# A change to a kernel

A Trainium2 kernel in raw Bass. Each change is traced through the code before it is run; then its result is given, and at the end why.

## The inputs

From the reference program:

~~~python
D_MODEL = 1024
BATCH = 1
SEQ = 256
DEPTH = 1
MIX_WIDTH = D_MODEL
N_MLSTM_HEADS = 4
MLSTM_HEAD_DIM = 128
MLSTM_WIDTH = N_MLSTM_HEADS * MLSTM_HEAD_DIM
N_SB_HEADS = 8
SB_HEAD_DIM = 64
SB_WIDTH = N_SB_HEADS * SB_HEAD_DIM
CONV_WIDTH = 4
MLSTM_CHUNK = 128
SB_BLOCK = 128
PROJ_WIDTH = 4 * MLSTM_WIDTH + 2 * N_MLSTM_HEADS + 3 * SB_WIDTH
PROJ_SPLITS = (2 * MLSTM_WIDTH, 3 * MLSTM_WIDTH, 4 * MLSTM_WIDTH,
               4 * MLSTM_WIDTH + N_MLSTM_HEADS, 4 * MLSTM_WIDTH + 2 * N_MLSTM_HEADS)
MEM_TOKENS = 256
N_XATTN_HEADS = 4
XATTN_HEAD_DIM = D_MODEL // N_XATTN_HEADS
PEER_HEADS = 8
PEER_N_KEYS = 128
PEER_N_EXPERTS = PEER_N_KEYS * PEER_N_KEYS
PEER_TOPK = 16
PEER_QUERY_DIM = 256
PEER_HALF = PEER_QUERY_DIM // 2
PEER_CHUNK = 128
EPS = 1e-6
DEPTH_2 = 2
N_META = 16
D_CONV = 512
CONV_A_WIDTH = 3
DN_HEADS = 4
DN_HEAD_DIM = 128
DN_DIM = DN_HEADS * DN_HEAD_DIM
DN_CONV_WIDTH = 4
DN_CHUNK = 64
D_MIX = D_CONV + DN_DIM
SWA_HEADS = 16
SWA_KV_HEADS = 4
def setup_inputs(seed=0):
    out = dict(first_inputs(seed))
    for name, value in second_inputs(seed + 1).items():
        if name != "x":
            out[name + "_2"] = value
    return out
def setup_inputs(seed=0):
    import zlib
    import numpy as np
    out = dict(_drawn_inputs(seed))
    spreads = {}
    factors = {'conv_b': 2.932,
     'igate_b': 64.0,
     'mlstm_norm_g': 3.519,
     'sb_norm_g': 3.438,
     'xattn_norm_g': 8.0,
     'mem_norm_g': 8.0,
     'ffn_norm_g': 7.608,
     'dn_norm_w_2': 3.315,
     'swa_q_norm_w_2': 8.0,
     'swa_k_norm_w_2': 8.0,
     'swa_sinks_2': 8.0}
    for name, (base, spread) in spreads.items():
        noise = np.random.default_rng([zlib.crc32(name.encode()), seed]).standard_normal(out[name].shape)
        drawn = base * np.exp(spread * noise) if base else spread * noise
        out[name] = __import__('jax').numpy.asarray(drawn.astype(out[name].dtype))
    for name, factor in factors.items():
        out[name] = (out[name] * factor).astype(out[name].dtype)
    return out
~~~

## The kernel

This version passes the check below. Parts that the changes do not touch are left out, as marked.

~~~python
from contextlib import ExitStack
import numpy as np
import concourse.bass as bass
from concourse import mybir
F32 = mybir.dt.float32
F32R = mybir.dt.float32r
U32 = mybir.dt.uint32
ALU = mybir.AluOpType
ACT = mybir.ActivationFunctionType
AX = mybir.AxisListType
P = 128
T1 = 256
T2 = 272
# ... lines 14 to 32 left out
    at, out = 0, {}
# ... lines 34 to 66 left out
        self.sems, self.marks, self.ends, self.e, self.sem, self.final = sems, {}, {}, None, None, False
# ... lines 68 to 71 left out
    def up(self, *key):
        assert self.marks.get(key, (self.sem,))[0] is self.sem
        self.n += 1
        self.marks[key] = (self.sem, self.n)
        self.ends[self.name] = (self.sem, self.n)
        return self.sem, 1
    def at(self, *key):
        return self.marks[key] if self.final else self.marks.get(key, (self.sem, 0))
    def now(self):
        return self.sem, self.n
    def end(self, name):
        return self.ends.get(name, (self.sem, 0)) if self.final else (self.sem, 0)
    def wait_ge(self, sem, value):
        if value and self.passed.get(sem.name, 0) < value:
            self.passed[sem.name] = value
            self.e.wait_ge(sem, value)
# ... lines 88 to 204 left out
def build(nc, d):
    top = ExitStack()
    with top:
        def sbuf(ctx, name, shape, dt=F32):
            return ctx.enter_context(nc.sbuf_tensor(name, shape, dt))
        def sem(name):
            return top.enter_context(nc.semaphore(name))
        T = Lane({s: sem(f"tensor_{s}") for s in STAGES})
        V = Lane({s: sem(f"vector_{s}") for s in STAGES})
        A = Lane({s: sem(f"scalar_{s}") for s in STAGES})
        G = Lane({s: sem(f"gpsimd_{s}") for s in STAGES})
        S = Lane({})
# ... lines 217 to 228 left out
        B = [top.enter_context(nc.psum_tensor(f"bank{i}", [P, 512], F32)) for i in range(8)]
# ... lines 230 to 232 left out
        with ExitStack() as ph:
            gains = [sbuf(ph, f"row{q}", [P, NC, T1]) for q in range(2)]
# ... lines 235 to 246 left out
        with ExitStack() as ph:
            vtok = sbuf(ph, "vtok", [P, 2, 512])
            og = sbuf(ph, "og", [P, 4, T1])
            qs = sbuf(ph, "qs", [P, 4, T1])
            ks = sbuf(ph, "ks", [P, 4, T1])
# ... lines 252 to 258 stand in the diff
        with ExitStack() as ph:
            qT = sbuf(ph, "qT", [P, 8, T1])
            O = [[sbuf(ph, f"o0{q}", [P, NC, P], F32R) for q in range(2)]]
# ... lines 262 to 266 left out
        with ExitStack() as ph:
# ... lines 268 to 272 left out
            with ExitStack() as two:
                O.append([sbuf(two, f"o1{q}", [P, NC, P], F32R) for q in range(2)])
# ... lines 275 to 302 left out
        with ExitStack() as ph:
            ain = sbuf(ph, "ain", [P, 2, 2 + T2])
            cva = sbuf(ph, "cva", [P, 2, T2])
            qkv = sbuf(ph, "qkv", [P, 12, T2])
# ... lines 307 to 318 stand in the diff
                                   for name, dims, sq in (("AT", [4], True), ("QKD", [4], True),
                                                          ("Qm", [2, 4], True), ("XX", [2, 4], True),
# ... lines 321 to 346 left out
        s_con = sem("con_loaded")
# ... lines 348 to 353 left out
        def C(name, lo=0, hi=None):
            at, n = CCOL[name]
            return con[:, at + lo:at + (n if hi is None else hi)]
# ... lines 357 to 359 left out
        ident = C("ident")
        eps = C("eps")
        SINK = vec[:, VCOL["sinks"][0]:VCOL["sinks"][0] + 16]
# ... lines 363 to 368 stand in the diff
                                 stop=(stop and k == len(pairs) - 1), skip_group_check=True)
            return ins
        def tr(out, in_, n):
            return T.e.transpose(out, in_, ident[0:n, 0:n])
        def copyA(out, in_):
            return A.e.activation(out, in_, ACT.Copy, bias=0.0, scale=1.0)
        def act(out, in_, func, bias=0.0, scale=1.0, accum=None):
            if accum is None:
                return A.e.activation(out, in_, func, bias=bias, scale=scale)
            return A.e.activation(out, in_, func, bias=bias, scale=scale, accum_out=accum)
        def stt(out, a, s, b, op0, op1):
            return V.e.scalar_tensor_tensor(out=out, in0=a, scalar=s, in1=b, op0=op0, op1=op1)
        def ts(out, a, s1, op0, s2=None, op1=None):
            if op1 is None:
                return V.e.tensor_scalar(out, a, s1, None, op0)
            return V.e.tensor_scalar(out, a, s1, s2, op0, op1)
# ... lines 385 to 416 left out
        def split_vector(n):
            w = slab(n)
            V.wait_ge(*A.at("whi", n))
            V.e.tensor_tensor(low(n), w, high(n).bitcast(F32), ALU.subtract).then_inc(*V.up("wlo", n))
# ... lines 421 to 424 left out
        def split_half_vector(i):
            hs = slice(1024 * i, 1024 * i + 1024)
            V.wait_ge(*A.at("whi", 0, i))
            V.e.tensor_tensor(low(0)[:, hs], slab(0)[:, hs], high(0)[:, hs].bitcast(F32), ALU.subtract).then_inc(*V.up("wlo", 0, i))
# ... lines 429 to 487 left out
        def proj_tok(name, i, j, lhs, block, last, ready):
# ... lines 489 to 498 left out
            if last:
                T.marks["slab", n] = T.now()
        def gain_scalar(key, src, g, width, hi, c):
            act(hi[:, c, 0:width], src[:, c, 0:width], ACT.Copy, scale=vcol(g, c)).then_inc(*A.up(key, "hi", c))
        def square_scalar(key, src, width, c, sq=sqT):
            act(sq[:, c, 0:width], src[:, c, 0:width], ACT.Square).then_inc(*A.up(key, "sq", c))
        def root_scalar(key, width, bank, rs=rsb):
            A.wait_ge(*T.at(key, "sum"))
            act(rs[:, 0:width], bank[:, 0:width], ACT.Sqrt, bias=eps).then_inc(*A.up(key, "root"))
        def gain_vector(key, src, g, width, split, c):
            hi, lo = split
            V.wait_ge(*A.at(key, "hi", c))
            stt(lo[:, c, 0:width], src[:, c, 0:width], vcol(g, c), hi[:, c, 0:width].bitcast(F32),
                ALU.mult, ALU.subtract).then_inc(*V.up(key, "lo", c))
        def norm_of_vector(key, width, rs=rsb):
            V.wait_ge(*A.at(key, "root"))
            V.e.reciprocal(rs[:, 0:width], rs[:, 0:width]).then_inc(*V.up(key, "rs"))
# ... lines 516 to 520 left out
        def squares_gpsimd(key, width, sq=sqT):
# ... lines 522 to 527 left out
        def sum_tensor(key, width, bank, sq=sqT):
            T.wait_ge(*G.at(key, "acc"))
            mm(bank[:, 0:width], [(C("o1024"), sq[:, 0, 0:width])]).then_inc(*T.up(key, "sum"))
        def columns_tensor(key, blocks, bank, rs=rsb):
            T.wait_ge(*V.at(key, "rs"))
            for n, (s, ln) in enumerate(blocks):
                ins = mm(bank[0:ln, 300 + n:301 + n], [(rs[0:1, s:s + ln], C("ones")[0:1, 0:1])])
            ins.then_inc(*T.up(key, "col"))
        def scaled_vector(to, bank, key, width, rs=rsb, np_=P):
            V.wait_ge(*V.at(key, "rs"))
            return V.e.tensor_tensor(to, bank, rs[0:np_, 0:width], ALU.mult)
        def gate_pair(g, c):
            return g[:, :, :, :].rearrange("p a c h -> p (a c h)")[:, 4 * c:4 * c + 36]
        def by_gate(x):
            return x.unsqueeze(1).unsqueeze(3).to_broadcast([P, 2, 8, 4])
# ... lines 543 to 549 stand in the diff
        def lstm_bufs(h):
            ea, ex = (t384[2 * h], t384[2 * h + 1]) if h < 3 else after_conv
# ... lines 552 to 555 left out
        def mix1_sync():
# ... lines 557 to 565 left out
            S.e.dma_start(con[:, HEAD:NCON], d["con"][:, HEAD:NCON]).then_inc(s_con, 16)
            S.e.dma_start(gates2[:, :, :, :], d["gates2"][:, :, :, :]).then_inc(s_con, 16)
# ... lines 568 to 570 left out
        def mix1_tensor():
# ... lines 572 to 601 left out
            T.wait_ge(*V.at("mrow"))
            T.wait_ge(s_con, 32)
# ... lines 604 to 625 left out
        def mlstm_tensor(h, s):
            ea, ex, b0, b1 = lstm_bufs(h)
            if s == 0:
# ... lines 629 to 631 left out
                    T.wait_ge(*V.at("ev", "w_in", 1, 1))
                if h == 2:
# ... lines 634 to 640 stand in the diff
                if h == 0:
                    T.wait_ge(*V.at("ccol"))
# ... lines 643 to 646 left out
            elif s == 7:
# ... lines 648 to 652 left out
                mm(None, [(vtok[:, 0, hc], ea[:, 0:T1], b0[:, 0:T1]), (vtok[:, 1, hc], ea[:, T1:384], b0[:, P:T1])])
                mm(None, [(C("ones"), ea[:, 0:T1], b0[:, T1:512]), (C("ones"), ea[:, T1:384], b0[:, T1 + P:512])]).then_inc(*T.up("lN", h))
            elif s == 14:
                T.wait_ge(*A.at("lsq", h))
                mm(b1[:, 0:T1], [(C("o128"), ea[:, 0:T1])]).then_inc(*T.up("lR", h))
        def mlstm_vector(h, s):
            ea, ex, b0, b1 = lstm_bufs(h)
            e0 = ex[:, 0:T1]
            if s == 2:
                V.wait_ge(*T.at("mb", h))
                V.wait_ge(*V.at("ccol"))
                V.wait_ge(*A.at("qk", 7))
                stt(ea[:, 0:T1], b0[:, 0:T1], ccol[:, 0, h:h + 1], NMI[:, 0:T1], ALU.add, ALU.add).then_inc(*V.up("t0", h))
            elif s == 3:
                stt(ea[:, T1:384], b0[:, P:T1], ccol[:, 1, h:h + 1], NMI[:, T1:384], ALU.add, ALU.add).then_inc(*V.up("t1", h))
# ... lines 668 to 671 left out
            elif s == 8:
                V.wait_ge(*T.at("lN", h))
                V.wait_ge(*A.at("tx", h))
                V.e.tensor_tensor(e0, b0[:, T1:512], e0, ALU.max).then_inc(*V.up("m0", h))
            elif s == 9:
                V.wait_ge(*V.at("m0", h))
                stt(e0, b0[:, T1:512], -1.0, e0, ALU.mult, ALU.max).then_inc(*V.up("m1", h))
            elif s == 10:
                V.wait_ge(*V.at("m1", h))
                V.e.reciprocal(e0, e0).then_inc(*V.up("m2", h))
# ... lines 682 to 685 left out
            elif s == 12:
                V.wait_ge(*V.at("m3", h))
                V.e.tensor_tensor(e0, b0[:, 0:T1], e0, ALU.mult).then_inc(*V.up("num", h))
            elif s == 16:
                V.wait_ge(*A.at("lroot", h))
                V.e.reciprocal(ea[:, 0:T1], ea[:, 0:T1]).then_inc(*V.up("rroot", h))
                V.wait_ge(*V.now())
                stt(mixed[:, h, :], e0, vcol("ml_g", h), ea[:, 0:T1], ALU.mult, ALU.mult).then_inc(*V.up("mix", h))
        def mlstm_scalar(h, s):
            ea, ex, b0, b1 = lstm_bufs(h)
# ... lines 696 to 698 left out
            elif s == 5:
                A.wait_ge(*V.at("t1", h))
                act(ex[:, 0:T1], b0[:, T1:2 * T1], ACT.Exp).then_inc(*A.up("tx", h))
# ... lines 702 to 704 left out
            elif s == 15:
                A.wait_ge(*T.at("lR", h))
                act(ea[:, 0:T1], b1[:, 0:T1], ACT.Sqrt, bias=eps).then_inc(*A.up("lroot", h))
        def stick_tensor(h, s):
            a, z, b, p, lo, hi = stick_bufs(h)
            if s == 0:
# ... lines 711 to 723 left out
                mm(b[:, T1:384], [(ks[lo:hi, p, P:T1], qs[lo:hi, p, P:T1])]).then_inc(*T.up("sS", h))
            elif s == 6:
                T.wait_ge(*V.at("sp", h))
                mm(None, [(C("ltri"), a[:, 0:T1], b[:, 0:T1]), (C("ones"), a[:, T1:384], b[:, P:T1])])
                mm(b[:, T1:384], [(C("ltri"), a[:, T1:384])]).then_inc(*T.up("sC", h))
# ... lines 729 to 734 left out
            elif s == 13 and h % 2:
                T.wait_ge(*A.at("ssq", h))
                mm(b[:, 0:T1], [(C("bd64"), z[:, 0:T1])]).then_inc(*T.up("sR", h))
        def stick_vector(h, s):
            a, z, b, p, lo, hi = stick_bufs(h)
# ... lines 740 to 756 left out
            elif s == 7:
                V.wait_ge(*T.at("sC", h))
                V.e.tensor_tensor(a[:, :], z[:, :], b[:, 0:384], ALU.subtract).then_inc(*V.up("sz", h))
            elif s == 15 and h % 2:
                V.wait_ge(*A.at("sroot", h))
                V.wait_ge(*T.at("lS", p))
                V.e.reciprocal(z[:, 0:T1], z[:, 0:T1]).then_inc(*V.up("sroot", h))
                V.wait_ge(*V.now())
                stt(mixed[:, 4 + p, :], qs[:, p, :], vcol("sb_g", p), z[:, 0:T1], ALU.mult, ALU.mult).then_inc(*V.up("mix", 4 + p))
        def stick_scalar(h, s):
            a, z, b, p, lo, hi = stick_bufs(h)
            if s == 3:
                A.wait_ge(*V.at("za", h))
                act(a[:, :], a[:, :], ACT.Exp, scale=-1.0).then_inc(*A.up("se", h))
            elif s == 4:
                A.wait_ge(*A.at("se", h))
                act(a[:, :], a[:, :], ACT.Ln, bias=1.0).then_inc(*A.up("sln", h))
# ... lines 774 to 776 left out
            elif s == 10:
                A.wait_ge(*T.at("sO", h))
                copyA(qs[lo:hi, p, :], b[lo:hi, 0:T1]).then_inc(*A.up("so", h))
# ... lines 780 to 784 left out
            elif s == 14 and h % 2:
                A.wait_ge(*T.at("sR", h))
                act(z[:, 0:T1], b[:, 0:T1], ACT.Sqrt, bias=eps).then_inc(*A.up("sroot", h))
# ... lines 788 to 805 left out
        def tap1_scalar(c):
# ... lines 807 to 811 left out
            act(cacc[:, k, :], pre[:, k, 3:3 + T1], ACT.Copy, scale=vcol("conv_w", 4 * c + 3)).then_inc(*A.up("tap1", c))
        def silu1_scalar(c):
            A.wait_ge(*V.at("cv", c, 2))
            act(qk[:, c, :], cacc[:, c % 2, :], ACT.Silu, bias=vcol("conv_b", c)).then_inc(*A.up("qk", c))
# ... lines 816 to 821 left out
        def values1_scalar(i):
            A.wait_ge(*V.at("n1", "col"))
            for j in range(2):
                A.wait_ge(*T.at("pj", "w_in", i, j))
                act(vtok[:, j, (i - 4) * 256:(i - 4) * 256 + 256], pbank("w_in", i, j)[:, 0:256], ACT.Copy,
                    scale=rcol[:, j:j + 1]).then_inc(*A.up("ev", "w_in", i, j))
# ... lines 828 to 834 left out
        def mix1_vector():
# ... lines 836 to 859 left out
            V.e.tensor_tensor(tmp, b[32:36, 0:T1], rsb[32:36, 0:T1], ALU.mult).then_inc(*V.up("gate_raw", 1))
            V.wait_ge(*V.now())
            ts(li, li, vcol("ib", 0, 4), ALU.add).then_inc(*V.up("gate_rows", 0))
            ts(tmp, tmp, vcol("fb", 0, 4), ALU.add).then_inc(*V.up("gate_rows", 1))
            V.wait_ge(*V.now())
            stt(MR, tmp, -1.0, tmp, ALU.mult, ALU.max).then_inc(*V.up("fabs"))
# ... lines 866 to 877 left out
            ts(lf, tmp, -1.0, ALU.mult, s2=0.0, op1=ALU.max).then_inc(*V.up("fneg"))
            V.wait_ge(*V.now())
            V.e.tensor_tensor(lf, lf, MR, ALU.add).then_inc(*V.up("lf"))
            V.wait_ge(*V.now())
            V.wait_ge(s_con, 32)
            V.e.tensor_tensor_scan(Bc, one1, lf, 0.0, ALU.mult, ALU.subtract).then_inc(*V.up("Bc"))
            V.wait_ge(*V.now())
            V.e.tensor_tensor(cc, li, Bc, ALU.subtract).then_inc(*V.up("cc"))
            V.wait_ge(*V.at("cc"))
# ... lines 887 to 895 stand in the diff
            V.e.tensor_copy(ccol[:, :, :].rearrange("p a b -> p (a b)"), B[3][:, 0:8]).then_inc(*V.up("ccol"))
            for x in MIX:
# ... lines 898 to 918 left out
                if name == "w_in" and i < 12:
                    V.wait_ge(*T.at("pj", name, i, j))
                    to = (qs if i < 10 else ks)[:, 2 * (i % 2) + j, :]
                    scaled_vector(to, pbank(name, i, j)[:, 0:T1], "n1", T1).then_inc(*V.up("ev", name, i, j))
# ... lines 923 to 925 left out
        def mix1_scalar():
# ... lines 927 to 950 left out
            act(MR, MR, ACT.Exp, scale=-1.0).then_inc(*A.up("fexp"))
            A.wait_ge(*A.now())
            act(MR, MR, ACT.Ln, bias=1.0).then_inc(*A.up("fln"))
# ... lines 954 to 966 left out
            for x in MIX:
# ... lines 968 to 990 left out
                if name == "w_in" and i > 11:
                    A.wait_ge(*T.at("pj", name, i, j))
                    act(vs[:, j, (i - 12) * 256:(i - 12) * 256 + 256], pbank(name, i, j)[:, 0:256], ACT.Copy,
                        scale=rcol[:, j:j + 1]).then_inc(*A.up("ev", name, i, j))
                elif name == "wkv" and i > 3:
                    A.wait_ge(*V.at("nm", "col"))
                    A.wait_ge(*T.at("pj", name, i, j))
                    act(vtm[:, j, (i - 4) * 256:(i - 4) * 256 + 256], pbank(name, i, j)[:, 0:256], ACT.Copy,
# ... lines 999 to 1006 stand in the diff
        UWAS = {(0, 1): ("xl", 0, 0), (1, 1): ("xl", 1, 0), (2, 1): ("ev", "wq", 3, 0), (3, 1): ("ev", "wq", 3, 1)}
# ... lines 1008 to 1031 left out
        def unit_vector(h, n, s):
# ... lines 1033 to 1037 left out
            elif s == 2:
                V.wait_ge(*V.at("xm", h, n))
                ts(q[:, 1:2], q[:, 0:1], -1.0 / 16.0, ALU.mult).then_inc(*V.up("xn", h, n))
            elif s == 4:
                V.wait_ge(*A.at("xe", h, n))
                V.e.reciprocal(q[:, 3:4], q[:, 2:3]).then_inc(*V.up("xr", h, n))
            elif s == 5:
                V.wait_ge(*V.at("xr", h, n))
                e = eb[h + 4 * n]
                ts(e[:, :], e[:, :], q[:, 3:4], ALU.mult).then_inc(*V.up("xp", h, n))
# ... lines 1048 to 1050 left out
            elif s == 10:
                V.wait_ge(*A.at("xh", h, n))
                hi, lo = O[n]
                cs = slice(2 * h, 2 * h + 2)
                V.e.tensor_tensor(lo[:, cs, :], b[:, 0:T1].rearrange("p (a t) -> p a t", a=2), hi[:, cs, :].bitcast(F32),
                                  ALU.subtract).then_inc(*V.up("xl", h, n))
        def unit_scalar(h, n, s):
            b = B[UBANK[h, n]]
            if s == 3:
                q = xst[:, 2 * h + n, :]
                A.wait_ge(*V.at("xn", h, n))
                act(eb[h + 4 * n][:, :], b[:, 0:T1], ACT.Exp, bias=q[:, 1:2], scale=1.0 / 16.0, accum=q[:, 2:3]).then_inc(*A.up("xe", h, n))
# ... lines 1063 to 1067 left out
        def xat_tensor_item(x):
# ... lines 1069 to 1073 left out
            elif what == "nxs":
                T.wait_ge(*G.at("nx", "acc"))
                mm(B[2][:, 0:T1], [(C("o1024"), sqT[:, 0, 0:T1])]).then_inc(*T.up("nx", "sum"))
# ... lines 1077 to 1134 left out
        def xat_vector_item(x):
            what = x[0]
            if what == "mixp":
                c = x[1]
                V.wait_ge(*A.at("mixhi", c))
                V.e.tensor_tensor(MM[1][:, c, :], mixed[:, c, :], MM[0][:, c, :].bitcast(F32), ALU.subtract).then_inc(*V.up("mixlo", c))
# ... lines 1141 to 1155 left out
            elif what == "xg":
# ... lines 1157 to 1164 left out
                to = htok[:, n, half * 512:half * 512 + 512]
# ... lines 1166 to 1471 left out
        def peer_scalar_item(x):
            if x[0] == "parts":
                ahead(N_PQ + x[1], split_scalar)
            elif x[0] == "scp":
                h = x[1]
                A.wait_ge(*T.at("sc", h))
                for n in range(2):
                    act(sc[:, n, 2 * h:2 * h + 2, :].rearrange("p a b -> p (a b)"), B[2 + h % 2][:, n * 256:n * 256 + 256],
                        ACT.Copy, scale=rcol[:, n:n + 1]).then_inc(*A.up("sc", n, h))
# ... lines 1481 to 1489 left out
            elif x[0] == "v":
# ... lines 1491 to 1495 left out
                act(a_, a_, ACT.Gelu, scale=rcol[:, n:n + 1]).then_inc(*A.up("gelu", q))
                A.wait_ge(*A.at("gelu", q))
                A.wait_ge(*V.at("gat", n, e_ // 16))
                act(a_, a_, ACT.Copy, scale=gat[:, n, e_ // 16, e_ % 16:e_ % 16 + 1]).then_inc(*A.up("act", q))
# ... lines 1500 to 1502 left out
                act(dg[q % NDG][:, :], ident, ACT.Copy, scale=acts[:, n, e_:e_ + 1]).then_inc(*A.up("diag", q))
# ... lines 1504 to 1604 left out
        def fin_vector():
            V.stage("fin")
            for c in range(NC):
                V.wait_ge(*A.at("an0", "hi", c))
                stt(HH[1][:, c, 144:T2], XR[:, c, P:T1], gfa[:, c:c + 1], HH[0][:, c, 144:T2].bitcast(F32),
                    ALU.mult, ALU.subtract).then_inc(*V.up("an0", "lo", c))
# ... lines 1611 to 1613 left out
        def fin_scalar():
            A.stage("fin")
            for half in range(2):
                A.wait_ge(*V.at("peer_x", 1, half))
                for c in range(4 * half, 4 * half + 4):
                    act(HH[0][:, c, 144:T2], XR[:, c, P:T1], ACT.Copy, scale=gfa[:, c:c + 1]).then_inc(*A.up("an0", "hi", c))
# ... lines 1620 to 1625 left out
            act(rsb[:, 16:T2], B[3][:, 16:T2], ACT.Sqrt, bias=gfa[:, 8:9]).then_inc(*A.up("an0", "root_x"))
            act(rsb[:, 0:16], B[3][:, 0:16], ACT.Sqrt, bias=eps).then_inc(*A.up("an0", "root"))
            act(rsf, B[2][:, 16:T2], ACT.Sqrt, bias=eps).then_inc(*A.up("nf", "root"))
# ... lines 1629 to 1631 left out
        NL = [[i for i, q in enumerate(LEVELS) if q < ln] for _, ln in CHUNKS]
        CSTEPS = [9 + 4 * (len(x) - 1) for x in NL]
# ... lines 1634 to 1639 stand in the diff
        CBANK = [(B[6], B[7]), (B[2], B[3]), (B[4], B[5])]
        RBANK = [(None, B[3], B[4], B[5]), (B[6], B[7], B[2], B[3]), (B[4], B[5], None, B[6])]
# ... lines 1642 to 1653 left out
        def an_sums_tensor():
            T.wait_ge(*A.at("an0", "sq", 1))
            mm(B[2][:, 144:T2], [(C("o1024"), SQL[:, c, :]) for c in range(NC)])
            mm(B[3][:, 144:T2], [(gf2(c), SQL[:, c, :]) for c in range(NC)]).then_inc(*T.up("an0", "sum"))
        def mix2_tensor():
# ... lines 1659 to 1670 left out
            for x in MIX2:
# ... lines 1672 to 1677 left out
                elif x[0] == "dcols":
                    T.wait_ge(*V.at("decay", 2))
                    T.wait_ge(*A.at("nf", "root"))
                    for ci, (s, ln) in enumerate(CHUNKS):
                        ins = mm(B[3][0:ln, 4 * ci:4 * ci + 4], [(bd[:, s:s + ln], ident[0:4, 0:4])])
# ... lines 1683 to 1692 left out
        def out2_tensor(i, j):
# ... lines 1694 to 1702 left out
            if j == 3:
                T.marks["slab", n] = T.now()
# ... lines 1705 to 1712 left out
        def part2_vector(c):
            V.wait_ge(*A.at("m2hi", c))
            V.e.tensor_tensor(HH[1][:, c, :], sqT[:, c, :], HH[0][:, c, :].bitcast(F32), ALU.subtract).then_inc(*V.up("m2lo", c))
        def delta_tensor(what, h, s):
            if what == "unit":
                q, sq = h, (bbt, kbe)[h]
                bs, bb = B[2 + 3 * q], (B[3 + 3 * q], B[4 + 3 * q])
                if s == 1:
                    T.wait_ge(*A.at("nf", "root"))
                    T.wait_ge(*A.at("usq", q, 3))
                    mm(bs[0:4, 0:T2], [(C("selc", 4 * k, 4 * k + 4), sq[:, k, :]) for k in range(4)]).then_inc(*T.up("usum", q))
                elif 4 <= s <= 7:
                    k = s - 4
                    if k == 0:
                        T.wait_ge(*V.at("urs", q))
                        T.wait_ge(*V.at("dcols", 2))
                        T.wait_ge(*V.at("dtb"))
# ... lines 1730 to 1763 stand in the diff
                    x = qkv[:, base + k, :]
                    stt(x, x, float(128 ** -0.5) if q == 0 else 1.0, B[3 + 3 * q + k % 2][:, 0:T2], ALU.mult, ALU.mult).then_inc(*V.up("unit", q, k))
            elif what == "be" and s == 1:
                b = B[(6, 7, 2, 3)[h]][:, 0:T2]
                V.wait_ge(*T.at("be", h))
                V.wait_ge(*V.at("unit", 1, h))
                V.e.tensor_tensor(kbt[:, h, :], qkv[:, 4 + h, :], b, ALU.mult).then_inc(*V.up("tk", h))
                V.wait_ge(*A.at("qkv", 8 + h))
                v_ = qkv[:, 8 + h, :]
# ... lines 1773 to 1779 stand in the diff
                o_ = kbt[:, k, :]
                stt(o_, o_, vcol("dn_g", 0), B[2 + k][:, 0:T2], ALU.mult, ALU.mult).then_inc(*V.up("on", k))
# ... lines 1782 to 1784 left out
        def delta_scalar(what, h, s):
            if what == "unit":
                q = h
                if s == 0 and q == 1:
                    unit_squares(1)
# ... lines 1790 to 1796 stand in the diff
                A.wait_ge(*T.at("usum", 0))
                copyA(bbt[:, h, :], b).then_inc(*A.up("tb", h))
                act(ebT[:, h, :], b, ACT.Exp).then_inc(*A.up("tx2", h))
            elif what == "out" and s == 0:
                A.wait_ge(*A.at("o", 2))
# ... lines 1802 to 1808 stand in the diff
            Q4, X4, Y4 = Qm[ci], XX[ci], Yb[ci]
            X, XT = X4[:, 0, :, :], X4[:, 1, :, :]
            def at(b, h):
                return b[0:ln, h * ln:h * ln + ln]
            if s == 1:
                T.wait_ge(*V.at("tv", 3))
                T.wait_ge(*A.at("tx2", 3))
                for h in range(4):
                    ins = mm(at(b0, h), [(qkv[:, 4 + h, w], kbt[:, h, w])])
# ... lines 1818 to 1822 left out
            elif s == 5:
                T.wait_ge(*V.at("XT", ci, 0))
                if ci:
                    for h in range(4):
                        for r in HALVES:
                            ins = mm(b0[r, 64 * h:64 * h + 64], [(XT[r, h, 0:64], ident[r, r])])
                else:
                    for h in range(4):
                        ins = tr(at(b0, h), XT[:, h, :], ln)
                ins.then_inc(*T.up("trX", ci))
            elif ci and 7 <= s < CSTEPS[ci] - 6:
# ... lines 1834 to 1841 left out
                elif k == 2:
                    T.wait_ge(*A.at("Y", ci, l))
                    for h in range(4):
                        for r in HALVES:
                            ins = mm(b0[r, 64 * h:64 * h + 64], [(Y4[r, h, 0:64], XT[r, h, 0:64])])
# ... lines 1847 to 1889 left out
        def chunk_vector(ci, s):
# ... lines 1891 to 1894 left out
            if s == 0:
                for h in range(4):
                    V.wait_ge(*A.at("tb", h))
                    stt(A4[:, h, :], bbt[0:ln, h, w], cols[0:ln, ci, 0, h:h + 1], NMI[0:ln, 0:ln], ALU.subtract, ALU.add).then_inc(*V.up("dm", ci, h))
            elif s == 1 and ci < 2:
                V.e.tensor_tensor(el[0:ln, ci, 0, :], bbt[0:ln, :, s0 + ln - 1], cols[0:ln, ci, 0, :], ALU.subtract).then_inc(*V.up("el", ci))
            elif s == 3:
# ... lines 1902 to 1904 left out
                if ci:
                    for i, r in enumerate(HALVES):
                        V.e.tensor_tensor(X[r, :, 64:P], heads(b0, ln)[r, :, r], A4[r, :, r], ALU.mult).then_inc(*V.up("td", ci, i))
                    up, lo = HALVES
                    V.wait_ge(*V.at("tqk", ci))
                    V.e.tensor_tensor(A4[up, :, lo], heads(b0, ln)[up, :, lo], A4[up, :, lo], ALU.mult).then_inc(*V.up("ta", ci))
                else:
                    V.wait_ge(*V.now())
                    V.e.tensor_tensor(A4[:, :, :], heads(b0, ln), A4[:, :, :], ALU.mult).then_inc(*V.up("ta", ci))
            elif s == 4 and ci:
# ... lines 1915 to 1917 left out
                V.e.tensor_tensor(XT[:, :, 0:64], wide(C("id64")), Q4[:, 0, :, 0:64], ALU.subtract).then_inc(*V.up("XT", ci, 0))
            elif s == 4:
# ... lines 1920 to 1922 left out
                V.e.tensor_tensor(XT, wide(ident[0:ln, 0:ln]), Q4[:, 0, :, :], ALU.subtract).then_inc(*V.up("XT", ci, 0))
            elif 7 <= s < CSTEPS[ci] - 2:
                l, k = 1 + (s - 7) // 4, (s - 7) % 4
                if k == 3 and ci and l == 6:
                    V.wait_ge(*T.at("YX", ci, 6))
                    ts(XT[HALVES[0], :, 64:P], packed(b0)[HALVES[0], :, :], -1.0, ALU.mult).then_inc(*V.up("XT", ci, 6))
                elif k == 3 and ci:
                    V.wait_ge(*T.at("XY", ci, l))
                    V.e.tensor_tensor(X[:, :, 0:64], X[:, :, 0:64], packed(b1), ALU.subtract).then_inc(*V.up("X", ci, l))
                    V.e.tensor_tensor(XT[:, :, 0:64], XT[:, :, 0:64], packed(b0), ALU.subtract).then_inc(*V.up("XT", ci, l))
                elif k == 3:
                    V.wait_ge(*T.at("YX", ci, l))
                    if l + 1 in NL[ci]:
                        V.wait_ge(*T.at("XY", ci, l))
                        V.e.tensor_tensor(X, X, heads(b1, ln), ALU.subtract).then_inc(*V.up("X", ci, l))
                    V.e.tensor_tensor(XT, XT, heads(b0, ln), ALU.subtract).then_inc(*V.up("XT", ci, l))
# ... lines 1939 to 1945 left out
        def chunk_scalar(ci, s):
# ... lines 1947 to 1953 left out
            elif s == 6:
                A.wait_ge(*T.at("trX", ci))
                if ci:
                    copyA(XX[ci][:, 0, :, 0:64], packed(b0)).then_inc(*A.up("X", ci))
                else:
                    copyA(XX[ci][:, 0, :, :], heads(b0, ln)).then_inc(*A.up("X", ci))
# ... lines 1960 to 2077 left out
        def tap2_scalar(i, j):
# ... lines 2079 to 2083 left out
            act(cacc2[:, k, :], pre2[:, k, 3:3 + T2], ACT.Copy, scale=vcol("dn_conv", 4 * c + 3)).then_inc(*A.up("tap2", c))
# ... lines 2085 to 2087 left out
        def side2_vector(i, j):
# ... lines 2089 to 2100 left out
            else:
# ... lines 2102 to 2108 left out
                elif part == 1:
# ... lines 2110 to 2112 left out
                    ts(cva[:, k, :], ain[:, k, 2:2 + T2], vcol("conv_a", 3 * c + 2), ALU.mult).then_inc(*V.up("ca0", c))
# ... lines 2114 to 2141 left out
        def mix2_vector():
# ... lines 2143 to 2155 left out
            V.wait_ge(*G.at("rows_zero"))
            scaled_vector(be, B[6][0:4, 0:T2], "an0", T2, np_=4).then_inc(*V.up("be_raw"))
            V.e.tensor_tensor(tmp2, B[6][32:36, 0:T2], rsb[32:36, 0:T2], ALU.mult).then_inc(*V.up("dt_raw"))
            V.wait_ge(*V.now())
            ts(tmp2, tmp2, vcol("dtb", 0, 4), ALU.add).then_inc(*V.up("dtb"))
            V.wait_ge(*V.now())
            stt(gg, tmp2, -1.0, tmp2, ALU.mult, ALU.max).then_inc(*V.up("dabs"))
# ... lines 2163 to 2215 left out
        def decay_vector():
            V.wait_ge(*A.at("dln"))
            stt(sp_, tmp2, 0.0, gg, ALU.max, ALU.add).then_inc(*V.up("dsp"))
            V.wait_ge(*V.now())
            V.wait_ge(*A.at("alog"))
            ts(gg, sp_, ea4, ALU.mult, s2=-1.0, op1=ALU.mult).then_inc(*V.up("gg"))
# ... lines 2222 to 2227 stand in the diff
                V.e.reciprocal(rsf, rsf).then_inc(*V.up("nf", "rs"))
                V.wait_ge(*V.now())
# ... lines 2230 to 2235 left out
        def mix2_scalar():
# ... lines 2237 to 2241 left out
            act(be, be, ACT.Sigmoid).then_inc(*A.up("beta"))
            A.wait_ge(*V.at("dabs"))
            act(gg, gg, ACT.Exp, scale=-1.0).then_inc(*A.up("dexp"))
            act(ea4, vcol("alog", 0, 4), ACT.Exp).then_inc(*A.up("alog"))
            A.wait_ge(*A.at("dexp"))
            act(gg, gg, ACT.Ln, bias=1.0).then_inc(*A.up("dln"))
# ... lines 2248 to 2284 left out
            square_scalar("fn0", xT, T2, c)
        def mix2_gpsimd():
# ... lines 2287 to 2294 stand in the diff
                    G.wait_ge(*A.at("tx2", 3))
                    G.wait_ge(*T.at("usum", 1))
# ... lines 2297 to 2343 left out
        def ffn_vector(l):
# ... lines 2345 to 2358 left out
            def low(c):
                V.wait_ge(*A.at("ahi", l, c))
                V.e.tensor_tensor(actT[1][:, c, 0:nt], ga[:, c % 3, 0:nt], actT[0][:, c, 0:nt].bitcast(F32), ALU.subtract).then_inc(*V.up("alo", l, c))
# ... lines 2362 to 2397 left out
        def ffn_scalar(l):
# ... lines 2399 to 2408 left out
            for c in range(22):
# ... lines 2410 to 2420 left out
                act(ga[:, s, 0:nt], gp[:, s, 2 + at - lo:2 + T2 - lo], ACT.Copy, scale=vcol(f"fc{l}", 3 * c + 2)).then_inc(*A.up("gin", l, c))
# ... lines 2422 to 2447 left out
        def ob(it):
# ... lines 2449 to 2451 left out
        def k_sum_tensor(c):
# ... lines 2453 to 2455 left out
            mm(B[2][0:4, 0:T2], [(C("selq", 16 * c, 16 * c + 4), tw[c][:, :])], c == 0, c == 1).then_inc(*T.up("rsum2", "k", c))
# ... lines 2457 to 2733 left out
        def swa_vector():
# ... lines 2735 to 2738 left out
            for x in SWA:
# ... lines 2740 to 2757 left out
                elif x[0] == "kn" and x[1] == "rcp":
                    V.wait_ge(*A.at("rroot2", "k"))
                    V.e.reciprocal(nk_[0:4, :], nk_[0:4, :]).then_inc(*V.up("rrow", "k"))
# ... lines 2761 to 2781 left out
        def swa_scalar():
            A.stage("swa")
            A.wait_ge(*T.at("pj", "dn0", 15))
            for x in SWA:
# ... lines 2786 to 2791 left out
                if x[0] == "pj" and x[1] == "sv":
# ... lines 2793 to 2796 left out
                    act(vt2[0:ln, n, :], pbank("sv", i, n)[0:ln, 0:256], ACT.Copy,
                        scale=rcol[0:ln, n:n + 1]).then_inc(*A.up("ev", "sv", i, n))
# ... lines 2799 to 2802 left out
                elif x[0] == "kn" and x[1] == "root":
                    A.wait_ge(*T.at("rsum2", "k", 1))
                    A.wait_ge(*G.at("nk_zero"))
                    act(nk_[0:4, :], B[2][0:4, 0:T2], ACT.Sqrt, bias=eps[0:4, :], scale=1.0 / 64).then_inc(*A.up("rroot2", "k"))
# ... lines 2807 to 2888 left out
def constants():
    c = np.zeros((P, NCON), np.float32)
    def put(name, a):
        at, n = CCOL[name]
        c[0:a.shape[0], at:at + n] = a
    i = np.arange(P)
    put("ident", np.eye(P))
    put("o1024", np.full((P, P), 1.0 / 1024))
    put("o128", np.full((P, P), 1.0 / 128))
    put("bd64", (i[:, None] // 64 == i[None, :] // 64) / 64.0)
    put("ltri", (i[:, None] >= i[None, :]) * 1.0)
    put("ones", np.ones((P, P)))
    z = np.zeros((P, P))
    inc = np.where(i[:, None] <= i[None, :], 0.0, NEG)
    stc = np.where(i[:, None] < i[None, :], 0.0, NEG)
# ... lines 2904 to 2913 stand in the diff
    put("id64", (j == k) * 1.0)
    m16 = np.zeros((P, 16))
    cur = np.where(i[None, :] <= i[:, None], 0.0, NEG)
    prev = np.where(i[None, :] > i[:, None], 0.0, NEG)
    put("mb1", np.concatenate([m16, prev, cur], 1))
    put("mb0", np.concatenate([m16, cur], 1))
    put("mbm", cur[0:16, 0:16])
    put("one272", np.ones((P, 272)))
    put("eps", np.full((P, 1), EPS))
    put("selc", np.broadcast_to(np.eye(4).reshape(1, 16), (P, 16)))
    sq = np.zeros((P, 8, 16))
    for q in range(8):
        sq[0:64, q, 2 * q] = sq[64:P, q, 2 * q + 1] = 1.0
    put("selq", sq.reshape(P, 128))
    return c
def pack(w, n, kc, f):
    return np.ascontiguousarray(w.reshape(kc, P, n, f).transpose(2, 1, 0, 3).reshape(n, P, kc * f))
def cols_of(a):
    a = a.reshape(a.shape[0] // P, P, -1)
    return a.transpose(1, 0, 2).reshape(P, -1)
def kernel(**inputs):
# ... lines 2935 to 2939 left out
    vec = np.zeros((P, NVEC), np.float32)
    def put(name, x):
        at, n = VCOL[name]
        vec[0:x.shape[0], at:at + n] = x
    for name, src in (("mix_g", "mix_norm_g"), ("xat_g", "xattn_norm_g"), ("mem_g", "mem_norm_g"), ("ffn_g", "ffn_norm_g"),
                      ("conv_b", "conv_b"), ("ml_g", "mlstm_norm_g"), ("sb_g", "sb_norm_g"), ("dn_g", "dn_norm_w_2")):
        put(name, cols_of(a[src][0]))
    put("fin_g", cols_of(a["final_norm_g"]))
    put("conv_w", cols_of(a["conv_w"][0].T))
    for l in range(2):
        put(f"an{l}", cols_of(a["attn_norm_w_2"][l]))
        put(f"fn{l}", cols_of(a["ffn_norm_w_2"][l]))
        put(f"fc{l}", cols_of(a["ffn_conv_w_2"][l].T))
    put("conv_a", cols_of(a["conv_a_w_2"][0].T))
    put("dn_conv", cols_of(a["dn_conv_w_2"][0].T))
    put("sq_g", cols_of(np.concatenate([a["swa_q_norm_w_2"][0]] * 2)))
# ... lines 2956 to 3002 left out
~~~

## The check

Each version is built for the chip and then run in the instruction-level simulator with its race detector on. The run must end, and the outputs must be finite and agree with the reference within bounds. A version can fail by a data race, a semaphore race, a deadlock, NaN or inf, wrong values, a read of memory that it has not written, or a refusal by the build. The simulator fills memory that was never written with NaN and refuses most reads of bytes that still belong to an earlier tile.

## Change 1, to the kernel above

~~~diff
--- before.py
+++ after.py
@@ -252,7 +252,9 @@
             vs = sbuf(ph, "vs", [P, 2, 512])
             pre = sbuf(ph, "pre", [P, 2, 3 + T1])
             cacc = sbuf(ph, "cacc", [P, 2, T1])
-            rows = sbuf(ph, "rows", [P, 8, T1])
+            rows = sbuf(ph, "rows", [P, 6, T1])
+            mrow = sbuf(ph, "mrow", [P, 2, T1], F32R)
+            sel1 = sbuf(ph, "sel1", [P, 512], F32R)
             ccol = sbuf(ph, "ccol", [P, 2, 4])
             t384 = [sbuf(ph, f"t384_{i}", [P, 384]) for i in range(8)]
         mixed = qk
@@ -307,12 +309,14 @@
             pre2 = sbuf(ph, "pre2", [P, 2, 3 + T2])
             cacc2 = sbuf(ph, "cacc2", [P, 2, T2])
             rows2 = sbuf(ph, "rows2", [P, 5, T2])
+            rows3 = sbuf(ph, "rows3", [P, 2, T2], F32R)
+            sel2 = sbuf(ph, "sel2", [P, 512], F32R)
             cols = sbuf(ph, "cols", [P, 3, 5, 4])
             bbt = sbuf(ph, "bbt", [P, 4, T2])
             ebT = sbuf(ph, "ebT", [P, 4, T2])
             kbt = sbuf(ph, "kbt", [P, 4, T2])
             kbe = sbuf(ph, "kbe", [P, 4, T2])
-            nrm = sbuf(ph, "nrm", [P, 2, T2])
+            nrm = sbuf(ph, "nrm", [P, 2, T2], F32R)
             el = sbuf(ph, "el", [P, 3, 2, 4])
             AT, QKD, Qm, XX, Yb = ([sbuf(ph, f"{name}{ci}", [ln] + dims + [ln if sq else P])
                                     for ci, (_, ln) in enumerate(CHUNKS)]
@@ -363,6 +367,12 @@
         NMI, NMS = C("nmi"), C("nms")
         def bsel(h):
             return C("sel", h * P, h * P + P)
+        def bselr(selr, h):
+            return selr[:, h * P:h * P + P]
+        def two_terms(key, to, row):
+            V.e.tensor_copy(to[0:4], row).then_inc(*V.up(key, "hi"))
+            V.wait_ge(*V.now())
+            V.e.tensor_tensor(to[32:36], row, to[0:4].bitcast(F32), ALU.subtract).then_inc(*V.up(key, "two"))
         def mm(out, pairs, start=True, stop=True):
             for k, pr in enumerate(pairs):
                 ins = T.e.matmul(pr[2] if len(pr) > 2 else out, pr[0], pr[1], start=(start and k == 0),
@@ -543,7 +553,7 @@
         MIX = order_of(MIX_ORDER)
         TB = [(0, 128), (128, 128)]
         li, lf, Bc, cc, tmp, MR = (rows[0:4, i, :] for i in range(6))
-        mrow = rows[:, 6:8, :]
+        mrow2 = mrow
         one1 = C("one272")[0:4, 0:T1]
         rsm = memT[:, 0, :]
         after_conv = [x[:, :, :].rearrange("p a t -> p (a t)")[:, 0:384] for x in (cacc, pre)]
@@ -634,7 +644,8 @@
                     T.wait_ge(*A.at("ev", "w_in", 4, 1))
                 if h == 3:
                     T.wait_ge(*V.at("num", 0))
-                mm(b0[:, :], [(bsel(h), mrow.rearrange("p a t -> p (a t)"))]).then_inc(*T.up("mb", h))
+                T.wait_ge(*G.at("selr"))
+                mm(b0[:, :], [(bselr(sel1, h), mrow2[:, :, :].rearrange("p a t -> p (a t)"))]).then_inc(*T.up("mb", h))
             elif s == 1:
                 T.wait_ge(*A.at("qk", h))
                 T.wait_ge(*A.at("qk", 4 + h))
@@ -887,9 +898,13 @@
             V.e.tensor_tensor_scan(tmp, one1, cc, 0.0, ALU.mult, ALU.max).then_inc(*V.up("cmax"))
             V.wait_ge(*V.now())
             V.wait_ge(*G.at("mrow_zero"))
-            ts(rows[0:4, 6, :], tmp, -1.0, ALU.mult).then_inc(*V.up("mrow0"))
+            ts(lf, tmp, -1.0, ALU.mult).then_inc(*V.up("mrow0"))
             V.wait_ge(*V.now())
-            V.e.tensor_tensor(rows[0:4, 7, :], rows[0:4, 6, :], Bc, ALU.subtract).then_inc(*V.up("mrow"))
+            V.e.tensor_tensor(MR, lf, Bc, ALU.subtract).then_inc(*V.up("mrow1"))
+            two_terms("mrow0", mrow2[:, 0, :], lf)
+            V.wait_ge(*V.at("mrow1"))
+            two_terms("mrow1", mrow2[:, 1, :], MR)
+            V.marks["mrow",] = V.now()
             ahead(PLACE["w_in", 6], split_vector)
             outs1_vector(7)
             V.wait_ge(*T.at("ccol"))
@@ -999,8 +1014,10 @@
                         scale=rcol[:, 2 + j:3 + j]).then_inc(*A.up("ev", name, i, j))
         def mix1_gpsimd():
             G.stage("mix1")
-            G.e.memset(mrow, 0.0).then_inc(*G.up("mrow_zero"))
+            G.e.memset(mrow[:, :, :].bitcast(F32), 0.0).then_inc(*G.up("mrow_zero"))
             squares_gpsimd("n1", T1)
+            G.wait_ge(s_con, 32)
+            G.e.tensor_copy(sel1[:, :], C("sel")).then_inc(*G.up("selr"))
             squares_gpsimd("nm", T1)
         XAT = order_of(XAT_ORDER)
         UBANK = {(0, 0): 2, (1, 0): 3, (2, 0): 6, (3, 0): 7, (0, 1): 2, (1, 1): 3, (2, 1): 0, (3, 1): 1}
@@ -1634,6 +1651,9 @@
         MIX2 = order_of(MIX2_ORDER)
         be, gg, bd, tmp2, sp_ = (rows2[0:4, i, :] for i in range(5))
         nrm4 = nrm[0:4, :, :]
+        nrm2 = nrm
+        root4 = (gg, tmp2)
+        beta2, decay2 = (rows3[:, i, :] for i in range(2))
         ea4 = cols[0:4, 0, 4, 0:1]
         LV = C("lvl").rearrange("p (l i) -> p l i", l=6)
         HALVES = (slice(0, 64), slice(64, P))
@@ -1730,34 +1750,42 @@
                         T.wait_ge(*A.at("beta"))
                     if k > 1:
                         T.wait_ge(*V.at("unit", q, k - 2))
-                    mm(bb[k % 2][:, 0:T2], [(bsel(k), nrm[:, q, :])]).then_inc(*T.up("ub", q, k))
+                    mm(bb[k % 2][:, 0:T2], [(bselr(sel2, k), nrm2[:, q, :])]).then_inc(*T.up("ub", q, k))
             elif what == "bd" and s == 0:
                 if h in (1, 2):
                     T.wait_ge(*V.at("unit", 0, h + 1))
                 else:
                     T.wait_ge(*A.at("uroot", h // 3))
-                T.wait_ge(*V.at("decay", 2))
-                mm(B[2 + h][:, 0:T2], [(bsel(h), rows2[:, 2, :])]).then_inc(*T.up("bd", h))
+                T.wait_ge(*V.at("decay2", "two"))
+                mm(B[2 + h][:, 0:T2], [(bselr(sel2, h), decay2)]).then_inc(*T.up("bd", h))
             elif what == "be" and s == 0:
                 if h < 2:
                     T.wait_ge(*V.at("unit", 1, h + 2))
                 else:
                     T.wait_ge(*A.at("tx2", h - 2))
-                T.wait_ge(*A.at("beta"))
-                mm(B[(6, 7, 2, 3)[h]][:, 0:T2], [(bsel(h), rows2[:, 0, :])]).then_inc(*T.up("be", h))
+                T.wait_ge(*V.at("beta2", "two"))
+                mm(B[(6, 7, 2, 3)[h]][:, 0:T2], [(bselr(sel2, h), beta2)]).then_inc(*T.up("be", h))
             elif what == "out" and s == 1:
                 T.wait_ge(*A.at("osq"))
                 mm(B[7][0:4, 0:T2], [(C("selc", 4 * k, 4 * k + 4), kbe[:, k, :]) for k in range(4)]).then_inc(*T.up("osum"))
             elif what == "out" and 4 <= s <= 7:
                 k = s - 4
                 T.wait_ge(*V.at("ors"))
-                mm(B[2 + k][:, 0:T2], [(bsel(k), nrm[:, 0, :])]).then_inc(*T.up("ob", k))
+                mm(B[2 + k][:, 0:T2], [(bselr(sel2, k), nrm2[:, 0, :])]).then_inc(*T.up("ob", k))
+        def root_two(q, *key):
+            V.wait_ge(*(V.at("rlo", "u", 1) if key == ("o",) else V.at("rlo", "u", 0) if q else V.at("gg")))
+            V.e.reciprocal(sp_, root4[q]).then_inc(*V.up("rcp", *key))
+            V.wait_ge(*V.now())
+            V.e.tensor_copy(nrm2[0:4, q, :], sp_).then_inc(*V.up("rhi", *key))
+            V.wait_ge(*V.now())
+            V.e.tensor_tensor(nrm2[32:36, q, :], sp_, nrm2[0:4, q, :].bitcast(F32), ALU.subtract).then_inc(*V.up("rlo", *key))
         def delta_vector(what, h, s):
             if what == "unit":
                 q, base = h, (0, 4)[h]
                 if s == 3:
                     V.wait_ge(*A.at("uroot", q))
-                    V.e.reciprocal(nrm4[:, q, :], nrm4[:, q, :]).then_inc(*V.up("urs", q))
+                    root_two(q, "u", q)
+                    V.marks["urs", q] = V.now()
                 elif s > 4:
                     k = s - 5
                     V.wait_ge(*T.at("ub", q, k))
@@ -1773,7 +1801,8 @@
                 V.e.tensor_tensor(v_, v_, b, ALU.mult).then_inc(*V.up("tv", h))
             elif what == "out" and s == 3:
                 V.wait_ge(*A.at("oroot"))
-                V.e.reciprocal(nrm4[:, 0, :], nrm4[:, 0, :]).then_inc(*V.up("ors"))
+                root_two(0, "o")
+                V.marks["ors",] = V.now()
             elif what == "out" and s > 4:
                 k = s - 5
                 V.wait_ge(*T.at("ob", k))
@@ -1790,7 +1819,8 @@
                 elif s == 2:
                     A.wait_ge(*T.at("usum", q))
                     A.wait_ge(*G.at("nrm_zero"))
-                    act(nrm4[:, q, :], B[2 + 3 * q][0:4, 0:T2], ACT.Sqrt, bias=eps[0:4, :]).then_inc(*A.up("uroot", q))
+                    A.wait_ge(*V.at("decay", 2))
+                    act(root4[q], B[2 + 3 * q][0:4, 0:T2], ACT.Sqrt, bias=eps[0:4, :]).then_inc(*A.up("uroot", q))
             elif what == "bd" and s == 1:
                 b = B[2 + h][:, 0:T2]
                 A.wait_ge(*T.at("bd", h))
@@ -1802,7 +1832,7 @@
                 act(kbe[:, :, :], kbt[:, :, :], ACT.Square).then_inc(*A.up("osq"))
             elif what == "out" and s == 2:
                 A.wait_ge(*T.at("osum"))
-                act(nrm4[:, 0, :], B[7][0:4, 0:T2], ACT.Sqrt, bias=eps[0:4, :], scale=1.0 / 128).then_inc(*A.up("oroot"))
+                act(root4[0], B[7][0:4, 0:T2], ACT.Sqrt, bias=eps[0:4, :], scale=1.0 / 128).then_inc(*A.up("oroot"))
         def chunk_tensor(ci, s):
             (s0, ln), (b0, b1) = CHUNKS[ci], CBANK[ci]
             w = slice(s0, s0 + ln)
@@ -2222,6 +2252,10 @@
             V.wait_ge(*V.now())
             for ci, (s, ln) in enumerate(CHUNKS):
                 V.e.tensor_tensor_scan(bd[:, s:s + ln], C("one272")[0:4, 0:ln], gg[:, s:s + ln], 0.0, ALU.mult, ALU.add).then_inc(*V.up("decay", ci))
+            V.wait_ge(*A.at("beta"))
+            two_terms("beta2", beta2, be)
+            V.wait_ge(*V.at("decay", 2))
+            two_terms("decay2", decay2, bd)
         def final_norm_vector(c):
             if c == 0:
                 V.wait_ge(*A.at("nf", "root"))
@@ -2287,8 +2321,9 @@
             G.stage("mix2")
             G.wait_ge(*T.at("an0", "sum"))
             G.wait_ge(*V.at("gates2_f"))
-            G.e.memset(rows2[:, :, :], 0.0).then_inc(*G.up("rows_zero"))
-            G.e.memset(nrm[:, :, :], 0.0).then_inc(*G.up("nrm_zero"))
+            G.e.tensor_copy(sel2[:, :], C("sel")).then_inc(*G.up("sel2"))
+            G.e.memset(rows3[:, :, :].bitcast(F32), 0.0).then_inc(*G.up("rows_zero"))
+            G.e.memset(nrm[:, :, :].bitcast(F32), 0.0).then_inc(*G.up("nrm_zero"))
             for x in MIX2:
                 if x[0] == "kbe":
                     G.wait_ge(*V.at("tk", 3))
@@ -2904,10 +2939,10 @@
     put("nmi", np.concatenate([inc, z, inc], 1))
     put("nms", np.concatenate([stc, z, stc], 1))
     put("iota", np.broadcast_to(np.arange(16.0), (P, 16)))
-    sel = np.zeros((4, 4, P))
+    sel = np.zeros((36, 4, P))
     for h in range(4):
-        sel[h, h, :] = 1.0
-    put("sel", sel.reshape(4, 512))
+        sel[h, h, :] = sel[32 + h, h, :] = 1.0
+    put("sel", sel.reshape(36, 512))
     k, j = i[:, None] % 64, i[None, 0:64]
     lv = [((j // (2 * q) == k // (2 * q)) & (j // q % 2 == 1) & (k // q % 2 == 0)) * 1.0 for q in LEVELS[0:6]]
     put("lvl", np.concatenate(lv, 1))
~~~

### Trace

1. Hunks in order.
   - `rows` shrinks from 8 to 6 slots. `mrow` [P,2,256] and `sel1` [P,512] appear, both F32R.
   - `rows3` [P,2,272] and `sel2` [P,512] appear as F32R, and `nrm` becomes F32R.
   - Helpers `bselr` and `two_terms` are added, and `mrow2` names `mrow`.
   - The `mb` matmul takes `sel1` and `mrow2`, with a new wait on `selr`.
   - `mix1_vector` puts the two rows in `lf` and `MR`, then splits each.
   - `mix1_gpsimd` zeroes `mrow` through a bitcast, waits `s_con` 32 and copies `sel1`.
   - Names `nrm2`, `root4`, `beta2`, `decay2` are added.
   - The `ub`, `bd`, `be` and `ob` matmuls take `sel2`, and `root_two` replaces the in-place reciprocal.
   - The scalar roots go to `gg` or `tmp2`, with a wait on `decay` 2.
   - `decay_vector` splits `be` and `bd`. `mix2_gpsimd` fills `sel2`, `rows3` and `nrm`.
   - The constant `sel` gains rows 32 to 35.

2. Space. Phase one: `rows` gives back 2048 bytes, `mrow` takes 2048, `sel1` adds 2048. Phase two: `rows3` is 2·272·4 = 2176 and `sel2` 2048, together 4224 bytes. The other allocations are partly left out, so no total can be formed; this stays a small risk.

3. Arithmetic of the selector. `sel[h, h, :] = sel[32 + h, h, :] = 1.0` sets rows h and 32+h. For h=0 rows 0 and 32, for h=3 rows 3 and 35. `two_terms` writes the rounded value to partitions 0:4 and the remainder to 32:36. The product over 128 partitions is hi+lo with the other rows zero. `put` writes `c[0:36]`, and `reshape(36, 512)` matches. `C("sel")` spans all partitions, so the copies to `sel1` and `sel2` read initialised zeros beyond row 36. Does the enlarged `sel` spoil a remaining `bsel` use? That would need nonzero rows 32 to 35 in its moving operand; such users are in left-out lines. `nk_` is guarded by `nk_zero` where seen.

4. Operands. `tensor_tensor(to[32:36], row, to[0:4].bitcast(F32), ...)` has both SBUF inputs starting at partition 0, one quadrant, so the hang condition in the Trainium skill's VectorE page is not met. The output starts at 32, a quadrant start; the old gate line already moves 32:36 to 0:4. Both matmul operands are F32R. The `mb` output is 512 fp32, one bank; the others are 272. GpSimd touches SBUF only. The zero bytes written through the F32 bitcast are exact in F32R. Whether a builder check asks for an F32R writer there, the Trainium skill does not say.

5. `mix1_vector`. Is `lf` still needed when `ts(lf, tmp, -1.0, ...)` overwrites it? Its reader is the scan that makes `Bc`, and `V.wait_ge(*V.now())` follows that scan. `MR` was last read by the `lf + MR` add, likewise waited. Counts: if `mrow0` is n, the wait for n precedes `MR = lf - Bc` at n+1. The copy of `lf` raises n+2 and is waited for, the subtraction raises n+3. Then the wait for `mrow1` (n+1) is already satisfied, the copy of `MR` is n+4 and waited, the last is n+5. `V.marks["mrow",] = V.now()` gives n+5, and `T.wait_ge(*V.at("mrow"))` looks up the same tuple. All four writes are covered.

6. `mrow` zeros. `mrow_zero` is waited by Vector before its writes. Tensor reads all 128 partitions; its wait on `selr`, a later count of the same GpSimd semaphore, includes `mrow_zero`. `sel1` reads the constants after `s_con` 32, the total of the two 16-increments printed, and the value other engines already use. Could the wait block the sync queue? Those DMAs are issued in `mix1_sync`; the lines ahead of them are left out, but Vector needs the same value before the gates can finish.

7. `sel2` has no named waiter. Is its read ordered? GpSimd raises `sel2` as m, `rows_zero` as m+1, `nrm_zero` as m+2. Scalar waits `nrm_zero` before `uroot`, Vector waits `uroot`, and Tensor waits `urs`. For `bd` and `be`, Vector waited `rows_zero` before `be_raw`, and Tensor waits `decay2`/`beta2` `two`. A count of m+1 needs m increments before it, so the copy is included.

8. `rows2` is no longer zeroed. The matmuls that read `rows2[:, 2, :]` and `rows2[:, 0, :]` over 128 partitions now read `rows3`, which is zeroed. `dcols` reads `bd`, partitions 0:4 only. The remaining printed names are `rows2[0:4, ...]`. No unwritten read appears.

9. `root4`, trip q=0. Scalar writes `gg` after `decay` 2, so the three scans reading `gg` are complete. Vector waits `uroot` 0 and `gg`, so the read of `sp_` by the `gg` line is complete before `sp_` is overwritten. Reciprocal, wait, copy to `nrm2[0:4, 0]`, wait, remainder to 32:36; `urs` marks the last count.
   Trip q=1: `tmp2` was read by `dsp`, before `decay` 2. `sp_` is reused after `rlo u 0`.
   Trip `o`: scalar rewrites `gg`; Vector's first reciprocal lies behind `urs`, `ub`, the unit results and the chunks leading to `osum`. The overwrite of `nrm2[:, 0]` follows `ub` 0..3, which Vector waited for. `("o",)` takes the `rlo u 1` branch.

10. Deadlock question: can scalar's new wait on `decay` 2 cross Vector? `decay_vector` needs `dln`, `alog` and `beta`, all straight-line scalar work. Adding `beta` adds nothing, since `dln` comes later on scalar. Vector's place for `decay_vector` against unit step 3 is left out. `root_two` itself waits for `gg`, so both sides assume the same order; no printed cycle appears.

11. Precision. Hi plus rounded lo keeps nearly full fp32, so the large log-domain rows of `mrow` and `decay` lose little. A single-term F32R row would have been the danger; every row feeding these matmuls is split.

12. Layout shifts move later phases over other old bytes. `sel2` is written behind `an0 sum` and `gates2_f`, the waits that guarded the old memsets. The `end` marks indicate phase ordering, but those lines are left out. The riskiest new access is Tensor's unnamed read of `sel2`, closed by the `nrm_zero`/`rows_zero` chain. The forecast is a pass, with residual risk in space, in relocated buffers and in the builder's view of F32R zeros.

Verdict before the run: it passes the check (chance of passing: 77 in 100).

### Result

The version passed the check.

## Why change 1 passed

A near version failed with a data race:

~~~text
RaceCondition: Single-core race (core 0)
WRITE(rows2) without proper synchronization with prior op READ(rows2) which is DVE instruction #1455, but this WRITE is only synchronized with DVE instructions through #1454.
Prior Instruction I-2612 : DVE TensorTensor wait:S[vector_mix2]>=65 out=[dt.float32r@nrm_set+17408:[[544, 4], [1, 272]]] in=[dt.float32@rows2_set+1088:[[1360, 4], [1, 272]], dt.float32@nrm_set:[[544, 4], [1, 272]]] op=AluOpType.subtract  update:S[vector_mix2]++1
Current Instruction I-2614 : DVE Reciprocal wait:S[scalar_mix2]>=38 out=[dt.float32@rows2_set+1088:[[1360, 4], [1, 272]]] in=[dt.float32@rows2_set+816:[[1360, 4], [1, 272]]]  update:S[vector_mix2]++1
~~~

From that version to this one:

~~~diff
--- before.py
+++ after.py
@@ -1774,4 +1774,5 @@
                 mm(B[2 + k][:, 0:T2], [(bselr(sel2, k), nrm2[:, 0, :])]).then_inc(*T.up("ob", k))
         def root_two(q, *key):
+            V.wait_ge(*(V.at("rlo", "u", 1) if key == ("o",) else V.at("rlo", "u", 0) if q else V.at("gg")))
             V.e.reciprocal(sp_, root4[q]).then_inc(*V.up("rcp", *key))
             V.wait_ge(*V.now())
~~~

The weakest place is the one scratch row `sp_` that every call of `root_two` shares. A call ends with the subtraction that reads `sp_` and raises `rlo`; the next call begins with `V.e.reciprocal(sp_, root4[q])`, which overwrites it. Inside a call, `V.wait_ge(*V.now())` orders each step, but nothing after the last one covers `rlo`.

The added first line does: `V.at("gg")` for `q` 0, whose operation also reads `sp_`; `V.at("rlo", "u", 0)` for `q` 1; `V.at("rlo", "u", 1)` for `("o",)`.

The near version lacks only that line. Its message names DVE TensorTensor I-2612, reading `rows2_set+1088` and writing at `nrm_set+17408`, then Reciprocal I-2614 writing `rows2_set+1088`. The offsets count elements: 1088 is four rows of 272, the start of slot 4, which is `sp_`, and 17408 is 32 partitions of 544 elements, so the write is to slot 0 of `nrm` from partition 32. This is the `q` 0 subtraction followed by the `q` 1 reciprocal, which reads `rows2_set+816`, three rows of 272 in, the slot of `tmp2`, which is `root4[1]`. I-2614 waits only on `scalar_mix2`, and Vector was synchronized through #1454, one short of #1455.

The deciding rule, that a later overwrite on Vector needs synchronization with the earlier read, comes from the message. The VectorE page measures only stale same-engine read-after-write; harm from this write-after-read on a chip was not run.

The trace in hindsight. Step 9 decided it: it names the wait on `gg` before `sp_` is overwritten and says `sp_` is reused after `rlo u 0`, with the `("o",)` call taking `rlo u 1`. That is the line the near version lacks.

Step 12 is false in calling "Tensor's unnamed read of `sel2`" the riskiest new access: the near version's fault was the reuse of `sp_`.

Steps 2, 3, 6, 9, 10 and 12 rest partly on left-out lines: the space total, other `bsel` users, the head of `mix1_sync`, the path to `osum`, the place of `decay_vector`, and the phase ends. The pass settles these for the check, along with the builder's view of the F32R zeros.

To carry over. When a helper called repeatedly on one engine reuses a scratch row, check that each call's first write waits for the previous call's last read, not only that the steps inside one call are ordered.
